# A change to a kernel

A Trainium2 kernel in Tile. Each change is traced through the code before it is run; then its result is given, and at the end why.

## The inputs

From the reference program:

~~~python
D_MODEL = 1024
BATCH = 1
SEQ = 256
DEPTH = 1
ATT_HEADS = 8
HEAD_DIM = 64
ATT_WIDTH = ATT_HEADS * HEAD_DIM
MOBA_BLOCK = 256
MOBA_TOPK = 3
Q_CHUNK = 64
ATT_SCALE = 1.0 / math.sqrt(HEAD_DIM)
SSM_WIDTH = D_MODEL // 2
SSM_GROUP = 16
SSM_GROUPS = SSM_WIDTH // SSM_GROUP
SSM_STATE = 64
DT_MIN = 1e-3
DT_MAX = 1e-1
D_FF = 2816
N_ADA = 9
EPS = 1e-6
NEG = -1e30
IN_SPLITS = [ATT_WIDTH, 2 * ATT_WIDTH, 3 * ATT_WIDTH, 3 * ATT_WIDTH + SSM_WIDTH,
             3 * ATT_WIDTH + SSM_WIDTH + D_MODEL]
IN_COLS = 3 * ATT_WIDTH + SSM_WIDTH + 2 * D_MODEL
kernel_name = "hybrid_moba_s5_macaron_adaln"
_first_inputs = setup_inputs
_narrow_inputs = setup_inputs
~~~

The reference program's inputs, by name, type and shape:

~~~text
x: float32 [1, 256, 1024]
c: float32 [1, 1024]
w_ada: float32 [1, 1024, 9216]
b_ada: float32 [1, 9216]
norm_ffn1: float32 [1, 1024]
w_ffn1_in: float32 [1, 1024, 5632]
w_ffn1_out: float32 [1, 2816, 1024]
norm_mix: float32 [1, 1024]
w_in: float32 [1, 1024, 4096]
lam_re: float32 [1, 32, 64]
lam_im: float32 [1, 32, 64]
log_dt: float32 [1, 32]
ssm_b_re: float32 [1, 32, 64, 16]
ssm_b_im: float32 [1, 32, 64, 16]
ssm_c_re: float32 [1, 32, 16, 64]
ssm_c_im: float32 [1, 32, 16, 64]
ssm_d: float32 [1, 512]
w_glu: float32 [1, 512, 512]
b_glu: float32 [1, 512]
w_br_att: float32 [1, 512, 1024]
w_br_ssm: float32 [1, 512, 1024]
w_out: float32 [1, 1024, 1024]
norm_ffn2: float32 [1, 1024]
w_ffn2_in: float32 [1, 1024, 5632]
w_ffn2_out: float32 [1, 2816, 1024]
norm_final: float32 [1024]
~~~

## The kernel

This version passes the check below. Parts that the changes do not touch are left out, as marked.

~~~python
import math
from collections import deque
from contextlib import ExitStack
import concourse.bass as bass
import concourse.tile as tile
from concourse import mybir
from concourse._compat import with_exitstack
from concourse.masks import make_identity
F32 = mybir.dt.float32
F32R = mybir.dt.float32r
I32 = mybir.dt.int32
AF = mybir.ActivationFunctionType
ALU = mybir.AluOpType
S = 256
D = 1024
FF = 2816
KD = D // 128
NPAIR = FF // 256
HEADS = 8
SCALE = 0.125
EPS = 1e-6
MAGIC = 12582912.0
NC4 = S // 4
NRAW = 4
LATE = 6
NSPLIT = 5
AHEAD = 4
FILL_DELAY = 4
PUMP = 1
MIX_ADA = (0, 0, 1, 1, 1, 1, 1, 1, 1, 1, 1, 1, 1, 1)
HOLD = 3
RAWS = 2
KTILES = 7
WARM = (10, 0, 2, 2, 4)
HOOKS = ((3, 6, 7, 9), (6, 9, 10, 11))
ORDERED = 2
E_ = mybir.EngineType
MAN = None
STREAMED = ("h_hi", "h_lo", "big0", "big1", "ssm_L", "ssm_Pr", "ssm_Pi")
FILL = (
    ("ones", "cols0", "ada0", "ada1", "ada2", "ada3", "ada4"),
    ("ident", "cols", "ada5", "ada6", "ada7", "ada8", "dq", "ldt"),
    ("sel", "hbglu", "dt", "mag", "ang", "si", "co", "a_r", "a_i"),
    ("rows1", "nf") + tuple(f"scr{i}" for i in range(7)),
)
PAD0 = 384
PADW = 32
WN = 128
@with_exitstack
def kernel_body(ctx, tc, T, out):
    nc = tc.nc
    parts = {}
    def part(name):
        parts[name] = ctx.enter_context(tc.tile_pool(name=name, bufs=1))
        return parts[name]
    part("const")
    place = {}
    for i in range(5):
        for t in (STREAMED if i == 0 else ()) + (f"a{i}",):
            place[t] = f"str{i}"
        for t in FILL[i] if i < 4 else ():
            place[t] = f"fill{i}"
    part("str0").tile([128, PAD0 // 4], F32, name="pad0")
    for i in range(5):
        if i:
            part(f"str{i}")
        if i < 4:
            part(f"fill{i}")
    part("wts").tile([128, PADW // 4], F32, name="padw")
    place.update(w_hi="wts", w_lo="wts")
    pool = part("pool")
    class Const:
        def tile(self, shape, dt, name):
            return parts[place.get(name, "const")].tile(shape, dt, name=name)
    const = Const()
    psum = ctx.enter_context(tc.tile_pool(name="psum", bufs=1, space=bass.MemoryType.PSUM))
    def bank(i):
        return psum.tile([128, 512], F32, tag=f"bank{i}", name=f"bank{i}")
    def sb(tag, shape, dt=F32, bufs=1, name=None):
        return parts[place.get(tag, "pool")].tile(shape, dt, tag=tag, name=name or tag, bufs=bufs)
    x, w_ada, w_in = T["x"], T["w_ada"][0], T["w_in"][0]
    NFF = FF // 128
    raw_items = []
    quanta = []
    def add_unit(view, srcs, halves):
        raw_items.append(("w", view, srcs))
        for f in halves:
            quanta.append((len(raw_items) - 1, f))
    def in_unit(w, c0):
        add_unit(
            [KD, 256], [(slice(None), w[:, c0:c0 + 256].rearrange("(k p) c -> p k c", p=128))],
            [lambda r: r[:, :, 0:128], lambda r: r[:, :, 128:256]],
        )
    def two_unit(w, c0, c1):
        add_unit(
            [KD, 256],
            [(slice(128 * i, 128 * i + 128), w[:, c:c + 128].rearrange("(k p) c -> p k c", p=128))
             for i, c in enumerate((c0, c1))],
            [lambda r: r[:, :, 0:128], lambda r: r[:, :, 128:256]],
        )
    def row_unit(w, k0):
        add_unit(
            [2, D], [(slice(None), w[k0 * 128:(k0 + 2) * 128, :].rearrange("(k p) c -> p k c", p=128))],
            [lambda r: r[:, 0:1, :], lambda r: r[:, 1:2, :]],
        )
    def ada_unit(v, j):
        raw_items.append(("a", [2, D], [(
            slice(None),
            w_ada[j * 256:(j + 1) * 256, v * D:(v + 1) * D].rearrange("(k p) c -> p k c", p=128),
        )], v, j))
    def ada_block(b):
        raw_items.append(("b", [KD, 256], [
            (slice(128 * n, 128 * n + 128),
             w_ada[:, v * D + b * 128:v * D + (b + 1) * 128].rearrange("(k p) c -> p k c", p=128))
            for n, v in enumerate((1, 0))
        ]))
    def ffn_plan(first):
        if first:
            pairs = [(first,)] + [(j, j + 1) for j in range(first + 1, NFF, 2)]
            outs = [2, 2, 4] + [2] * (len(pairs) - 3)
        else:
            pairs = [(j, j + 1) for j in range(0, NFF, 2)]
            outs = [0] + [2] * (len(pairs) - 1)
        plan, o = [], 0
        for p, n in zip(pairs, outs):
            plan.append(("in", p))
            for _ in range(min(n, NFF - HOLD - o)):
                plan.append(("out", o))
                o += 1
        while o < NFF - HOLD:
            plan.append(("out", o))
            o += 1
        return plan
    def ffn_units(w_gu, w_down, first, spread):
        spread = deque(spread)
        units = []
        if first:
            fc = first * 128
            for kb in range(KD):
                ada_block(kb)
                src = w_gu[kb * 128:(kb + 1) * 128, :].rearrange("p (g f) -> p g f", g=2)[:, :, 0:fc]
                raw_items.append(("s", kb, src))
                for n in range(2):
                    quanta.append((len(raw_items) - 1, lambda r, n=n: r[n]))
        for kind, a in ffn_plan(first) + [("out", o) for o in range(NFF - HOLD, NFF)]:
            if kind == "in":
                if len(a) == 2:
                    units.append(lambda a=a: in_unit(w_gu, a[0] * 128))
                    units.append(lambda a=a: in_unit(w_gu, FF + a[0] * 128))
                else:
                    units.append(lambda a=a: two_unit(w_gu, a[0] * 128, FF + a[0] * 128))
            elif a % 2 == 0:
                units.append(lambda a=a: row_unit(w_down, a))
        total, put, room = len(spread), 0, len(units) - 5
        for n, u in enumerate(units):
            u()
            while put < total and put * room < total * (n + 1):
                ada_unit(*spread.popleft())
                put += 1
    ffn_units(T["w_ffn1_in"][0], T["w_ffn1_out"][0], KTILES, [(v, j) for v in (2, 4, 3) for j in range(4)])
    mix_ada = deque((v, j) for v in (5, 7, 6) for j in range(4))
    def mix_sprinkle(n=1):
        for _ in range(n):
            if mix_ada:
                ada_unit(*mix_ada.popleft())
    def quarter_units(w, n):
        for j in range(n):
            add_unit(
                [4, 512], [(slice(None), w[:, j * 512:(j + 1) * 512].rearrange("(k p) c -> p k c", p=128))],
                [lambda r: r[:, :, 0:256], lambda r: r[:, :, 256:512]],
            )
    def v_units():
        for j in range(2):
            add_unit(
                [4, 512], [(slice(None), w_in[j * 512:(j + 1) * 512, 1024:1536].rearrange("(k p) c -> p k c", p=128))],
                [lambda r: r[:, 0:2, :], lambda r: r[:, 2:4, :]],
            )
    for n, c0 in enumerate((0, 256, 512, 768, 1536, 1792)):
        if n == 4:
            v_units()
        in_unit(w_in, c0)
        mix_sprinkle(MIX_ADA[n])
    for j in range(8):
        in_unit(w_in, 2048 + 256 * j)
        mix_sprinkle(MIX_ADA[6 + j])
    quarter_units(T["w_glu"][0], 1)
    quarter_units(T["w_br_att"][0], 2)
    quarter_units(T["w_br_ssm"][0], 2)
    for j in range(4):
        row_unit(T["w_out"][0], 2 * j)
    assert not mix_ada
    ffn_units(T["w_ffn2_in"][0], T["w_ffn2_out"][0], 0, [(8, j) for j in range(4)])
    state = {"loaded": 0, "split": 0, "q": 0, "bank": 3}
    done = set()
    raw_tiles = {}
    split_tiles = {}
    acc = {}
    pe_fill = deque()
    held = {}
    def load():
        while state["loaded"] < len(raw_items):
            i = state["loaded"]
            item = raw_items[i]
            own = item[0] == "s"
            ring = held.setdefault(own, [])
            size = 4 if own else NRAW
            if len(ring) >= size and ring[-size] not in done:
                break
            ring.append(i)
            if own:
                slot, src = item[1] % 4, item[2]
                fc = src.shape[2]
                if slot < 2:
                    r = [sb(f"a{1 + 2 * slot + n}", [128, 1, fc]) for n in range(2)]
                    for n in range(2):
                        nc.sync.dma_start(out=r[n], in_=src[:, n:n + 1, :])
                else:
                    g = sb(f"ssm_G{slot - 2}", [128, 2, fc])
                    nc.sync.dma_start(out=g, in_=src)
                    r = [g[:, n:n + 1, :] for n in range(2)]
            else:
                a, b = item[1]
                r = sb("raw", [128, 2048], bufs=NRAW)[:, 0:a * b].rearrange("p (a b) -> p a b", a=a)
# ... lines 224 to 227 left out
    def consume_ada(i):
# ... lines 229 to 233 left out
        for k in range(2):
            cs = csil[:, 2 * j + k, 0:1]
            if j == 0 and k == 0:
                nc.vector.tensor_scalar(a, r[:, k, :], cs, None, op0=ALU.mult)
            else:
                nc.vector.scalar_tensor_tensor(out=a, in0=r[:, k, :], scalar=cs, in1=a, op0=ALU.mult, op1=ALU.add)
        if j == 3:
            ada_done(v)
    def finish(i):
        done.add(i)
        load()
    def run_ada(i):
        while i < len(raw_items) and raw_items[i][0] == "a" and i not in done:
            consume_ada(i)
            finish(i)
            i += 1
    def split_hi(k):
        i, view = quanta[k]
        r = view(raw_tiles[i])
        a, b = r.shape[1:]
        hi = sb("w_hi", [128, 1024], F32R, bufs=NSPLIT)[:, 0:a * b].rearrange("p (a b) -> p a b", a=a)
        nc.scalar.copy(hi, r)
        state["split"] += 1
        return k, r, hi
    def split_lo(k, r, hi):
        i = quanta[k][0]
        a, b = r.shape[1:]
        lo = sb("w_lo", [128, 1024], F32R, bufs=NSPLIT)[:, 0:a * b].rearrange("p (a b) -> p a b", a=a)
        nc.vector.tensor_tensor(out=lo, in0=r, in1=hi.bitcast(F32), op=ALU.subtract)
        split_tiles[k] = (hi, lo)
        if k + 1 == len(quanta) or quanta[k + 1][0] != i:
            raw_tiles.pop(i)
            finish(i)
            run_ada(i + 1)
    def ensure_split(q):
        while state["split"] <= min(q, len(quanta) - 1) and quanta[state["split"]][0] in raw_tiles:
            split_lo(*split_hi(state["split"]))
    def fill(force=False):
        if pe_fill and (force or pe_fill[0][0] <= state["q"]):
            pe_fill.popleft()[1]()
    def nextq(ahead=AHEAD):
        q = state["q"]
        state["q"] += 1
        ensure_split(q + ahead)
        assert q in split_tiles
        return split_tiles.pop(q)
    def mm3(o, st, mv, first, last):
        nc.tensor.matmul(o, st[0], mv[0], start=first, stop=False)
        nc.tensor.matmul(o, st[0], mv[1], start=False, stop=False)
        nc.tensor.matmul(o, st[1], mv[0], start=False, stop=last)
    rows = [const.tile([n, 128], F32, name=f"rows{i}") for i, n in enumerate((8, 80, 56))]
# ... lines 285 to 291 left out
    def small_loads():
        r0 = 0
        for nm in ("lam_re", "lam_im"):
            nc.gpsimd.dma_start(out=rows[2][r0:r0 + 16, :], in_=T[nm][0].rearrange("(i g) p -> i (g p)", g=2))
            r0 += 16
        for nm, n in (("norm_mix", 8), ("norm_ffn2", 8), ("ssm_d", 4), ("b_glu", 4)):
            nc.gpsimd.dma_start(out=rows[2][r0:r0 + n, :], in_=T[nm].rearrange("o (k p) -> (o k) p", p=128))
            r0 += n
        nc.gpsimd.dma_start(out=ldt2, in_=T["log_dt"].rearrange("o (i g) -> (o g) i", g=2))
    ones = const.tile([128, 128], F32, name="ones")
    nc.vector.memset(ones, 1.0)
    one1 = ones[:, 0:1]
    mhalf = const.tile([128, 2], F32, name="mhalf")
    nc.vector.memset(mhalf, -0.5)
    ident = const.tile([128, 128], F32, name="ident")
    make_identity(nc, ident)
    csil = const.tile([128, KD, 32], F32, name="csil")
    nc.gpsimd.memset(csil, 0.0)
    xT = const.tile([128, KD, S], F32, name="xT")
    ldt2 = const.tile([2, 16], F32, name="ldt2")
    sel = const.tile([2, 2, 64], F32, name="sel")
    cols0 = const.tile([128, 80], F32, name="cols0")
    cols = const.tile([128, 56], F32, name="cols")
    bada = cols0[:, 0:72].rearrange("p (v k) -> p v k", k=KD)
    ldt = const.tile([128, 16], F32, name="ldt")
    norm_cols = {1: cols0[:, 72:80], 4: cols[:, 32:40], 7: cols[:, 40:48]}
    hbglu = const.tile([128, 4], F32, name="hbglu")
    dq = const.tile([128, 16], F32, name="dq")
    lam_r, lam_i = cols[:, 0:16], cols[:, 16:32]
    def small_inputs():
        p = bank(7)
        nc.tensor.transpose(p[:, 0:56], rows[2], ident[0:56, 0:56])
        nc.tensor.matmul(p[:, 64:80], sel.rearrange("k a b -> k (a b)"), ldt2, start=True, stop=True)
        nc.vector.tensor_copy(cols, p[:, 0:56])
        nc.vector.tensor_copy(ldt, p[:, 64:80])
        nc.vector.tensor_scalar(hbglu, cols[:, 52:56], 0.5, None, op0=ALU.mult)
        dv = dq.rearrange("p (j n) -> p j n", n=4)
        for n in range(4):
            nc.scalar.copy(dv[96:128, :, n], cols[32 * n:32 * n + 32, 48:52])
    ada = {v: const.tile([128, KD], F32, name=f"ada{v}") for v in range(9)}
    def ada_cols(v, p, ks):
        o, b, g = ada[v][:, ks], bada[:, v, ks], norm_cols[v][:, ks] if v in norm_cols else None
        if len(p.shape) == 3:
            o, b, g = (z if z is None else z.rearrange("p (q n) -> p q n", n=2) for z in (o, b, g))
        if v in norm_cols:
            nc.vector.scalar_tensor_tensor(out=o, in0=p, scalar=1.0, in1=b, op0=ALU.add, op1=ALU.add)
            nc.vector.tensor_tensor(out=o, in0=o, in1=g, op=ALU.mult)
        else:
            nc.vector.tensor_tensor(out=o, in0=p, in1=b, op=ALU.add)
            if v % 3 == 2:
                nc.vector.tensor_scalar(o, o, 0.5, None, op0=ALU.mult)
    def spacer():
        p = bank(state["bank"])
        nc.tensor.transpose(p[:, 0:8], rows[0], ident[0:8, 0:8])
    def ada_done(v):
        a = acc.pop(v)
        def sums():
            p = bank(state["bank"])
            for q in range(4):
                nc.tensor.matmul(
                    p[32 * q:32 * q + 32, 0:256], ones[:, 0:32], a[:, q * 256:(q + 1) * 256], start=True, stop=True,
                    tile_position=(0, 32 * q),
                )
            rs = sb("ada_rows", [128, 256])
            nc.scalar.copy(rs, p[:, 0:256])
            pe_fill.appendleft((state["q"] + 1, lambda: turn_rows(rs)))
        def turn_rows(rs):
            p = bank(state["bank"])
            for n in range(2):
                nc.tensor.transpose(p[:, n * 128:n * 128 + 128], rs[:, n * 128:(n + 1) * 128], ident)
            ada_cols(v, p[:, 0:256].rearrange("p (n q c) -> p q n c", n=2, q=4)[:, :, :, 0], slice(0, KD))
            pe_fill.append((state["q"] + 2, spacer))
        pe_fill.append((state["q"] + FILL_DELAY, sums))
# ... lines 365 to 378 left out
    def ada_block_cols(b):
        a = block_sb.pop(b)
        p = bank(7)
        for n in range(2):
            nc.tensor.matmul(p[:, n:n + 1], a[:, n * 128:(n + 1) * 128], one1, start=True, stop=True)
        ks = slice(b, b + 1)
        ada_cols(1, p[:, 0:1], ks)
        ada_cols(0, p[:, 1:2], ks)
    def rstd_of(sums):
        r = sb("rstd", [128, 4], bufs=2)
        nc.vector.tensor_scalar(r[:, 0:2], sums, 1.0 / D, EPS, op0=ALU.mult, op1=ALU.add)
        nc.gpsimd.tensor_tensor(out=r[:, 2:4], in0=r[:, 0:2], in1=mhalf, op=ALU.pow)
        return r[:, 2:4]
    def rstd_rows(r, p):
        dg = sb("diag", [128, S])
        nc.vector.tensor_tensor(
            out=dg.rearrange("p (t c) -> p t c", t=2), in0=ident.unsqueeze(1).to_broadcast([128, 2, 128]),
            in1=r.unsqueeze(2).to_broadcast([128, 2, 128]), op=ALU.mult,
        )
        nc.tensor.matmul(p[:, 0:S], ones, dg, start=True, stop=True)
        return p[:, 0:S]
    def new_h():
        return sb("h_hi", [128, KD, S], F32R), sb("h_lo", [128, KD, S], F32R)
    def make_h(h, l, rb, ks):
        A, B = ada[3 * l + 1], ada[3 * l]
        pend = []
        def low():
            k, t = pend.pop(0)
            nc.vector.scalar_tensor_tensor(
                out=h[1][:, k, :], in0=t, scalar=B[:, k:k + 1], in1=h[0][:, k, :].bitcast(F32),
                op0=ALU.add, op1=ALU.subtract,
            )
        for k in ks:
# ... lines 412 to 417 left out
            if len(pend) > 1:
                low()
        while pend:
            low()
    def hk(h, k):
        return h[0][:, k, :], h[1][:, k, :]
    def tile_b(o, w, h, nk, c0=0):
        hi, lo = w
        for k in range(nk):
            mm3(o, (hi[:, k, c0:c0 + 128], lo[:, k, c0:c0 + 128]), hk(h, k), k == 0, k == nk - 1)
    def out_banks():
        bs = [bank(4 + j) for j in range(4)]
        return [bs[j // 2][:, (j % 2) * S:(j % 2) * S + S] for j in range(KD)]
    def proj_mm(ob, w, a, j, first, last):
        mm3_o = ob[j]
        wj = (w[0][:, 0, j * 128:(j + 1) * 128], w[1][:, 0, j * 128:(j + 1) * 128])
        nc.tensor.matmul(mm3_o, wj[0], a[0], start=first and j % 2 == 0, stop=False)
        nc.tensor.matmul(mm3_o, wj[0], a[1], start=False, stop=False)
        nc.tensor.matmul(mm3_o, wj[1], a[0], start=False, stop=last and j % 2 == 1)
    def tail_group(g, ob, ws, acts, gate):
        js = (2 * g, 2 * g + 1)
        for n in range(HOLD):
            for j in js:
                proj_mm(ob, ws[n], acts[n], j, False, n == HOLD - 1)
        def add():
            for j in js:
                nc.vector.scalar_tensor_tensor(
                    out=xT[:, j, :], in0=ob[j], scalar=gate[:, j:j + 1], in1=xT[:, j, :], op0=ALU.mult, op1=ALU.add
                )
        return add
    def add_to(o, a):
        nc.vector.tensor_tensor(out=o, in0=o, in1=a, op=ALU.add)
    def square(g, sq):
        nc.scalar.activation(sq, xT[:, 2 * g:2 * g + 2, :], AF.Square)
    def token_sums(p, parts, first=True, last=True):
        for n, z in enumerate(parts):
            for t in range(2):
                nc.tensor.matmul(
                    p[:, t:t + 1], z[:, t * 128:(t + 1) * 128], one1, start=(first and n == 0 and t == 0),
                    stop=(last and n == len(parts) - 1 and t == 1),
                )
        return p[:, 0:2]
    def proj_tail(ob, ws, acts, gate, each):
        sq = sb("h_lo", [128, KD // 2, 2, S])
        for g in range(KD // 2):
            tail_group(g, ob, ws, acts, gate)()
            each(g)
            square(g, sq[:, g])
            if g == 2:
                add_to(sq[:, 0], sq[:, 1])
                add_to(sq[:, 0], sq[:, 2])
        add_to(sq[:, 0], sq[:, 3])
        return lambda: [sq[:, 0, n, :] for n in range(2)]
    def final_tail(ob, ws, acts, gate, each):
        total, sq = sb("silu", [128, 2, S]), sb("act_f", [128, 2, S])
        for g in range(2):
            tail_group(g, ob, ws, acts, gate)()
            square(g, sq if g else total)
            each(g)
        add_to(total, sq)
        with tc.manual_schedule():
            p = bank(2)
            for g in range(2, 4):
                add = tail_group(g, ob, ws, acts, gate)
                if g == 3:
                    token_sums(p, [total[:, n, :] for n in range(2)], True, False)
                add()
                sq = sb(f"a{g}", [128, 2, S])
# ... lines 486 to 489 left out
                if g == 2:
                    last = sq
            r = rstd_of(token_sums(p, [sq[:, n, :] for n in range(2)], False, True))
            each(2)
            each(3)
        return r
    XW = S + 2
    def raw_rows(l, first_tag):
        A, B = ada[3 * l + 1], ada[3 * l]
# ... lines 499 to 506 left out
        def each(g):
            for n in range(2):
                j = 2 * g + n
                hi, lo = xg[g][:, n, 0, 0:S], xg[g][:, n, 1, 0:S]
                nc.scalar.activation(hi, xT[:, j, :], AF.Copy, scale=A[:, j:j + 1])
                stt(lo, xT[:, j, :], A[:, j:j + 1], hi.bitcast(F32), ALU.mult, ALU.subtract)
        return xg, each
    def raw_pair(xg, bs, ahead=AHEAD, mid=None, late=None):
        w = [nextq(ahead)]
        if mid:
            mid()
        w.append(nextq(ahead))
        for k in range(KD):
            if late and k == LATE:
                late()
            for (hi, lo), b in zip(w, bs):
                x_hi, x_lo = xg[k // 2][:, k % 2, 0], xg[k // 2][:, k % 2, 1]
                mm3(b[:, 0:XW], (hi[:, k, :], lo[:, k, :]), (x_hi, x_lo), k == 0, k == KD - 1)
    turn = ExitStack()
    def act_tile(g):
        return sb(f"a{g % 5}", [128, 2, 2, S], F32R)
    def ffn_evac(dst, pg, pu, f):
        hi, lo = dst[:, :, 0, :], dst[:, :, 1, :]
        nc.scalar.activation(f, pg, AF.Silu)
        nc.vector.tensor_tensor(out=f, in0=f, in1=pu, op=ALU.mult)
        nc.scalar.copy(hi, f)
        nc.vector.tensor_tensor(out=lo, in0=f, in1=hi.bitcast(F32), op=ALU.subtract)
    def evac_tile(g):
        return sb(("silu", "act_f")[g % 2], [128, 2, S])
    def ffn(h, gate, first, step, each, prepare=None, raw=None, final=False):
        acts = {}
        ng = 0 if first else 4
        raws = 0 if first else 2 * RAWS
        if first:
            pb = [bank(b) for b in range(first)]
            for kb in range(KD):
                order = ExitStack()
                if kb < ORDERED:
                    order.enter_context(tc.manual_schedule(engines=MAN))
                w = [nextq(1), nextq(0)]
                for n in range(2):
                    his, los = (z[:, 0] for z in w[n])
                    passes = ((his, 0), (his, 1), (los, 0))
                    for m in range(first * 3):
                        b, y = (m % first, m // first) if kb < ORDERED else divmod(m, 3)
                        if m % 3 == 0:
                            i = n * first + m // 3
# ... lines 554 to 558 left out
                        nc.tensor.matmul(
                            pb[b][:, n * S:(n + 1) * S], z[:, b * 128:(b + 1) * 128], h[hl][:, kb, :],
                            start=(kb == 0 and n == 0 and y == 0), stop=(kb == KD - 1 and n == 1 and y == 2),
                        )
                order.close()
            for b in range(first):
                if b % 2 == 0:
                    at, ev = act_tile(ng), evac_tile(ng)
                    ng += 1
                d = at[:, b % 2:b % 2 + 1]
                p3 = pb[b].rearrange("p (a b) -> p a b", a=2)
                ffn_evac(d, p3[:, 0:1, :], p3[:, 1:2, :], ev[:, b % 2:b % 2 + 1, :])
                acts[b] = (d[:, 0, 0, :], d[:, 0, 1, :])
        ob = None
        for kind, a in ffn_plan(first):
            if kind == "in":
                if a[0] < raws:
                    at = act_tile(ng)
                    ng += 1
                    raw(a[0] // 2, at)
                    for i, j in enumerate(a):
                        acts[j] = (at[:, i, 0, :], at[:, i, 1, :])
                    continue
                pg, pu = bank(0), bank(1)
                for p in (pg, pu):
                    for n in range(len(a)):
                        tile_b(p[:, n * S:(n + 1) * S], nextq(), h, KD)
                        step()
                at = act_tile(ng)
                ng += 1
                n = len(a)
# ... lines 590 to 600 left out
        while pe_fill:
            fill(True)
        ws = [nextq(ahead=NSPLIT - 1 - i) for i in range(HOLD)]
        each = each()
        if not final:
            turn.enter_context(tc.manual_schedule())
        return (final_tail if final else proj_tail)(
            ob, ws, [acts[NFF - HOLD + i] for i in range(HOLD)], gate, each
        )
    P16 = [128, 16]
    ssm = {}
    prep_ok = [True]
    def small(name, shape=P16):
        return const.tile(list(shape), F32, name=name)
    scr_n = iter(range(1000))
    def tt(o, a, b, op):
        nc.vector.tensor_tensor(out=o, in0=a, in1=b, op=op)
    def stt(o, a, s, b, op0, op1):
        nc.vector.scalar_tensor_tensor(out=o, in0=a, scalar=s, in1=b, op0=op0, op1=op1)
    def ts1(o, a, s0, op0, s1=None, op1=None):
        if op1 is None:
            nc.vector.tensor_scalar(o, a, s0, None, op0=op0)
        else:
            nc.vector.tensor_scalar(o, a, s0, s1, op0=op0, op1=op1)
    def scratch(n):
        return [const.tile(P16, F32, name=f"scr{next(scr_n)}") for _ in range(n)]
    def exp_exact(o, a):
        t, k, r, p = scratch(4)
        ts1(r, a, 88.0, ALU.min, -87.0, ALU.max)
        yield
        ts1(t, r, 1.0 / math.log(2.0), ALU.mult, MAGIC, ALU.add)
# ... lines 632 to 649 left out
    PI_A = 3.140625
    PI_B = 0.0009670257568359375
    PI_C = 6.277114152908325e-07
# ... lines 653 to 684 left out
    def together(*gens):
        gens = list(gens)
        while gens:
            for g in list(gens):
                if next(g, gens) is gens:
                    gens.remove(g)
                else:
                    yield
    def cmul(o_r, o_i, a_r, a_i, b_r, b_i, tmp):
        tt(o_r, a_r, b_r, ALU.mult)
        tt(tmp, a_i, b_i, ALU.mult)
        yield
        tt(o_i, a_r, b_i, ALU.mult)
        tt(o_r, o_r, tmp, ALU.subtract)
        yield
        tt(tmp, a_i, b_r, ALU.mult)
        tt(o_i, o_i, tmp, ALU.add)
        yield
    def csq(o_r, o_i, a_r, a_i):
        t, = scratch(1)
        tt(t, a_i, a_i, ALU.mult)
        stt(o_i, a_r, 2.0, a_i, ALU.mult, ALU.mult)
        tt(o_r, a_r, a_r, ALU.mult)
        tt(o_r, o_r, t, ALU.subtract)
    b_buf = sb("kT", [128, 3, 16, 16])
    b_raw, ptmp = [b_buf[:, 0], b_buf[:, 1]], b_buf[:, 2]
    pc_buf = sb("qT", [128, 4, 16, 16])
    pcs = [[pc_buf[:, 2 * i], pc_buf[:, 2 * i + 1]] for i in range(2)]
    c_raw = [sb(n, [128, 4, 2, 64]) for n in ("ssm_Pr", "ssm_Pi")]
    def ssm_loads():
        for i, nm in enumerate(("ssm_b_re", "ssm_b_im")):
            nc.sync.dma_start(out=b_raw[i], in_=T[nm][0].rearrange("(i g) p c -> (g p) i c", g=2))
        for i, nm in enumerate(("ssm_c_re", "ssm_c_im")):
            nc.sync.dma_start(out=c_raw[i][:, :, 0, :], in_=T[nm][0].rearrange("(j g) c p -> (g c) j p", g=8))
            nc.gpsimd.tensor_copy(c_raw[i][:, :, 1, :], c_raw[i][:, :, 0, :])
    def bc(a, n):
        return a.unsqueeze(2).to_broadcast([128, 16, n])
    Gp = [sb(f"big{i}", [128, 16, 4, 2, 16]) for i in range(2)]
    def ssm_prep():
# ... lines 724 to 755 left out
        R = sb("ssm_R", [128, 16, NC4])
        yield
        yield
        nc.scalar.copy(R, bc(mag, NC4))
        nc.gpsimd.memset(R[:, :, 0:1], 0.0)
        ssm["R"] = R
        yield
        pw = pcs
        def place(dst, tau, srcs):
            for d, s in zip(dst, srcs):
                for g in range(2):
                    nc.scalar.copy(d[64 * g:64 * g + 64, :, tau, g, :], s[64 * g:64 * g + 64])
# ... lines 768 to 782 left out
        for i in range(2):
# ... lines 784 to 789 left out
            for g in range(2):
                rs = slice(64 * g, 64 * g + 64)
                for d in (Cc[i][rs], Cm[i][rs, :, g, :]):
                    nc.scalar.activation(d, pv[rs, :, g, :], AF.Copy, scale=-1.0 if i else 1.0)
            yield
        G = [sb(f"ssm_G{i}", [128, 16, 128]) for i in range(2)]
        for i in range(2):
            for q in range(4):
# ... lines 798 to 806 left out
                yield
        ssm["G"] = G
        p = bank(2)
        for j in range(4):
# ... lines 811 to 826 left out
        L = ssm_L
        pq = p.rearrange("p (i c) -> p i c", c=32)
        k0 = sb("ssm_U", [128, 16, 32])
        hi = slice(96, 128)
        tt(k0[hi], ident[hi, 96:128].unsqueeze(1).to_broadcast([32, 16, 32]),
           dq[hi].unsqueeze(2).to_broadcast([32, 16, 32]), ALU.mult)
        tt(k0[hi], k0[hi], pq[hi], ALU.add)
        for t0 in range(4):
            rs = slice(32 * t0, 32 * t0 + 32)
            for t1 in range(t0, 4):
                s = 3 - (t1 - t0)
                src = k0[hi] if s == 3 else pq[32 * s:32 * s + 32]
                nc.scalar.copy(L[rs, :, t1, :], src)
        ssm["L"] = L
        yield
        H = [sb(f"big{i}", [128, 16, 4, 2, 16]) for i in range(2)]
# ... lines 843 to 847 left out
        for n in range(4):
# ... lines 849 to 862 left out
            yield
        ssm["H"] = H
        E = [(si, co)]
        e_r, e_i = co, si
        for n in range(2):
            n_r, n_i = small(f"e{n}r"), small(f"e{n}i")
            csq(n_r, n_i, e_r, e_i)
            e_r, e_i = n_r, n_i
        Pr = sb("ssm_Pr", [128, 16, NC4])
        Pi = sb("ssm_Pi", [128, 16, NC4])
        tm = Cm[0].rearrange("p i g c -> p i (g c)")
        nc.gpsimd.memset(Pr[:, :, 0:1], 1.0)
        nc.gpsimd.memset(Pi[:, :, 0:1], 0.0)
        yield
        k = 1
        while k < NC4:
            yield from cmul(Pr[:, :, k:2 * k], Pi[:, :, k:2 * k], Pr[:, :, 0:k], Pi[:, :, 0:k],
                 bc(e_r, k), bc(e_i, k), tm[:, :, 0:k])
            k *= 2
            if k < NC4:
                n_r, n_i = small(f"e{k}kr"), small(f"e{k}ki")
                csq(n_r, n_i, e_r, e_i)
                e_r, e_i = n_r, n_i
            yield
        ssm["P"] = (Pr, Pi)
    dist = const.tile([128, S], F32, name="dist")
    def attn_consts():
        di = sb("h_t", [128, S], I32, bufs=3)
        nc.gpsimd.iota(di, pattern=[[-1, S]], base=128, channel_multiplier=1)
        nc.vector.tensor_copy(dist, di)
        nc.gpsimd.affine_select(
            out=dist, in_=dist, compare_op=ALU.is_ge, fill=1.0e32, base=128,
            pattern=[[-1, S]], channel_multiplier=1,
        )
    def prepare(kb, i):
        at = HOOKS[kb == 1]
        if i == at[0]:
            ada_block_mm(kb)
        if i == at[1]:
            ada_block_cols(kb)
            make_h(h, 0, rb0, (kb,))
        if i == at[2]:
            ensure_split(2 * kb)
        if i == at[3]:
            ensure_split(2 * kb + 1)
        if i > 2 and kb > 1:
            pump(1, True)
    start = ExitStack()
    start.enter_context(tc.manual_schedule())
    warm_p = bank(6)
    def warm(n):
        for _ in range(n):
            nc.tensor.matmul(warm_p[:, 0:WN], ones, ones[:, 0:1].to_broadcast([128, WN]), start=True, stop=True)
    warm(WARM[0])
    nc.scalar.activation(const.tile([128, 1], F32, name="act0"), one1, AF.Silu)
# ... lines 918 to 920 left out
    ss = const.tile([128, 2], F32, name="ss0")
    xb = [bank(j) for j in range(4)]
    def x_copy(j, engine):
        engine(xT[:, 2 * j:2 * j + 2, :].rearrange("p a b -> p (a b)"), xb[j])
# ... lines 925 to 940 left out
    rb0 = sb("at_bias", [128, S])
# ... lines 942 to 956 left out
    for g in Gp + Cm + [ssm_L]:
        nc.gpsimd.memset(g, 0.0)
    start.close()
    prep = ssm_prep()
    def step1():
        fill()
        pump(PUMP)
    def pump(n, early=False):
        for _ in range(n):
            if prep_ok[0] or not early:
                next(prep, None)
    xg = []
    def raw_start(l, first_tag):
        g, f = raw_rows(l, first_tag)
        xg[:] = g
        return f
    def scaled(o, p, rb, bias, c):
        nc.vector.tensor_tensor(out=o, in0=p[:, 0:S], in1=rb, op=ALU.mult)
        nc.vector.tensor_copy(bias[:, c:c + 1], p[:, S:S + 1])
    def norm_pair(total, b, bs):
        rb, p = sb("at_bias", [128, S]), bank(b)
        r = rstd_of(token_sums(p, total()))
        dg = sb("diag", [128, S])
        def mid():
            nc.vector.tensor_tensor(
                out=dg.rearrange("p (t c) -> p t c", t=2), in0=ident.unsqueeze(1).to_broadcast([128, 2, 128]),
                in1=r.unsqueeze(2).to_broadcast([128, 2, 128]), op=ALU.mult,
            )
        def late():
            nc.tensor.matmul(p[:, 256:512], ones, dg, start=True, stop=True)
            nc.scalar.copy(rb, p[:, 256:512])
        raw_pair(xg, bs, 2, mid, late)
        turn.close()
        return rb
    total = ffn(h, ada[2], KTILES, step1, lambda: raw_start(1, 2), prepare=prepare)
    qT = sb("qT", [128, 4, S])
    qb = sb("rawb", [128, 8])
    pairs = [[bank(0), bank(1)], [bank(4), bank(5)], [bank(6), bank(7)]]
    raw_pair(xg, pairs[0], 2)
    rb = norm_pair(total, 2, pairs[1])
    for _ in prep:
        pass
    kT = sb("kT", [128, 4, S])
    attn_consts()
    def raw_evac(n):
        for c in range(2):
            j = 2 * n + c
            t = sb("act_f", [128, 2, S])[:, c, :]
            scaled(t, pairs[n][c], rb, qb, j)
            nc.scalar.activation((qT, kT)[j // 4][:, j % 4, :], t, AF.Identity, bias=qb[:, j:j + 1])
    raw_evac(0)
    raw_pair(xg, pairs[2])
    raw_evac(1)
    pairs.append([bank(0), bank(1)])
    raw_pair(xg, pairs[3])
    raw_evac(2)
    raw_evac(3)
    h = new_h()
    make_h(h, 1, rb, range(KD))
    vb = [bank(2), bank(3)]
    vt = [sb(f"v{t}", [128, 512]) for t in range(2)]
    for q in range(4):
        w = nextq()
        for kk in range(2):
            k = 2 * q + kk
            for t in range(2):
                ts = slice(t * 128, (t + 1) * 128)
                mm3(vb[t], (h[0][:, k, ts], h[1][:, k, ts]), (w[0][:, kk, :], w[1][:, kk, :]), k == 0, k == KD - 1)
    for t in range(2):
        nc.scalar.copy(vt[t], vb[t])
    pe_fill.appendleft((0, spacer))
    U = sb("ssm_U", [128, 16, NC4 + 1])
    nc.gpsimd.memset(U[:, :, 0:1], 0.0)
    for j in range(4):
        p = bank(4 + j)[:, 0:S]
        tile_b(p, nextq(), h, KD)
        fill()
        pv = p.rearrange("p (c t) -> p t c", t=4)
        for n in range(4):
            for t in range(4):
                o = U[32 * t:32 * t + 32, 4 * j + n, 1:NC4 + 1]
                i_ = pv[32 * n:32 * n + 32, t, :]
                if t < 2:
                    nc.scalar.copy(o, i_)
                else:
                    nc.vector.tensor_copy(o, i_)
    S_b = {}
    def s_mm(f):
        S_b[f] = (bank(2), bank(3))
        for i in range(8):
            for n in range(2):
                nc.tensor.matmul(
                    S_b[f][n][:, i * 64:(i + 1) * 64], ssm["G"][n][:, 8 * f + i, :],
                    U[:, 8 * f + i, 0:NC4], start=True, stop=True,
                )
    Xs = {}
    scan_b = []
    def scan(f):
        Pr, Pi = (t[:, 8 * f:8 * f + 8, :] for t in ssm["P"])
        Rf = ssm["R"][:, 8 * f:8 * f + 8, :].rearrange("p a b -> p (a b)")
        sr, si = (b.rearrange("p (a b) -> p a b", a=8) for b in S_b[f])
        shp = [128, 8, NC4]
        ac = sb(f"a{f}", [128, 2] + shp[1:])
        a, c = ac[:, 0], ac[:, 1]
        if f == 0:
            scan_b.append(sb("a3", [128, 2] + shp[1:]))
        b = scan_b[0][:, f]
        flat = lambda z: z.rearrange("p a b -> p (a b)")
        tt(a, Pr, sr, ALU.mult)
        tt(b, Pi, si, ALU.mult)
        tt(a, a, b, ALU.add)
        tt(c, Pr, si, ALU.mult)
        tt(b, Pi, sr, ALU.mult)
        tt(c, c, b, ALU.subtract)
        yield
        z = sb("a2", [128, 2] + shp[1:])
        zr, zi = z[:, 0], z[:, 1]
        nc.vector.tensor_tensor_scan(out=flat(zr), data0=Rf, data1=flat(a), initial=0.0, op0=ALU.mult, op1=ALU.add)
        nc.vector.tensor_tensor_scan(out=flat(zi), data0=Rf, data1=flat(c), initial=0.0, op0=ALU.mult, op1=ALU.add)
        xr, xi = a, c
        tt(xr, Pr, zr, ALU.mult)
        yield
        tt(b, Pi, zi, ALU.mult)
        tt(xr, xr, b, ALU.subtract)
        tt(xi, Pr, zi, ALU.mult)
        tt(b, Pi, zr, ALU.mult)
        tt(xi, xi, b, ALU.add)
        Xs[f] = (xr, xi)
        yield
    Y_b = {}
    def y_mm(f, m):
        if m == 0:
            Y_b[f] = bank(2 + f)
        jj, t = divmod(m, 4)
        o = Y_b[f][:, jj * S + t * NC4:jj * S + (t + 1) * NC4]
        for y in range(3):
            for n in range(4):
                i = 4 * jj + n
                ii = 8 * f + i
                if y < 2:
                    st, mv = ssm["H"][y][:, ii, t].rearrange("p g c -> p (g c)"), Xs[f][y][:, i, :]
                else:
                    st, mv = ssm["L"][:, ii, t, :], U[:, ii, 1:NC4 + 1]
                nc.tensor.matmul(
                    o[32 * n:32 * n + 32], st, mv, start=(y == 0), stop=(y == 2), tile_position=(0, 32 * n)
                )
    yg = {}
    def gelu(f):
        if f == 0:
            yt = sb("a2", [128, 4, S])
            yg.update({j: yt[:, j, :] for j in range(4)})
        for j in range(2):
            nc.scalar.activation(
                yg[2 * f + j].rearrange("p (c t) -> p t c", t=4),
                Y_b[f][:, j * S:(j + 1) * S].rearrange("p (t c) -> p t c", t=4), AF.Gelu_apprx_tanh,
            )
    at_s = []
    sc_b = {}
    pn = {}
    ya = []
    pv_b = {}
    def qk_mm(hd):
        j, o = hd // 2, 64 * (hd % 2)
        p = bank(0)
        sc_b[hd] = p
        nc.tensor.matmul(p[:, 0:128], qT[o:o + 64, j, 0:128], kT[o:o + 64, j, 0:128], start=True, stop=True)
        nc.tensor.matmul(p[:, 128:384], qT[o:o + 64, j, 128:256], kT[o:o + 64, j, :], start=True, stop=True)
    def softmax(hd):
        p = sc_b.pop(hd)
        bt = sb("at_bias", [128, S])
        nc.scalar.mul(bt, dist, -(2.0 ** -(hd + 1)) / SCALE)
        if not at_s:
            at_s.append(sb("a4", [128, 2, 512]))
        s = at_s[0][:, hd % 2, 0:384]
        st = sb("at_st", [128, 8], bufs=2)
        e = sb("at_e", [128, 384], bufs=2)
        regs = [(slice(0, 128), slice(128, 256)), (slice(128, 384), slice(0, 256))]
        for n, (r, b) in enumerate(regs):
            nc.vector.tensor_tensor_reduce(
                out=s[:, r], in0=bt[:, b], in1=p[:, r], scale=1.0, scalar=-3.0e38,
                op0=ALU.add, op1=ALU.max, accum_out=st[:, n:n + 1],
            )
        nc.vector.tensor_scalar(st[:, 2:4], st[:, 0:2], -SCALE, None, op0=ALU.mult)
        for n, (r, b) in enumerate(regs):
            nc.scalar.activation(
                e[:, r], s[:, r], AF.Exp, bias=st[:, 2 + n:3 + n], scale=SCALE, accum_out=st[:, 4 + n:5 + n]
            )
        nc.vector.reciprocal(st[:, 6:8], st[:, 4:6])
        for n, (r, b) in enumerate(regs):
            nc.vector.tensor_scalar(e[:, r], e[:, r], st[:, 6 + n:7 + n], None, op0=ALU.mult)
        pn[hd] = e
    pts = {}
    def p_t(hd):
        e = pn.pop(hd)
        p = bank(1)
        for n in range(3):
            nc.tensor.transpose(p[:, n * 128:(n + 1) * 128], e[:, n * 128:(n + 1) * 128], ident)
        t = sb(("silu", "act_f")[hd % 2], [128, 384])
        nc.scalar.copy(t[:, 0:256], p[:, 0:256])
        nc.scalar.copy(t[:, 256:384], p[:, 256:384])
        pts[hd] = t
    def pv_mm(hd):
        if hd % 2 == 0:
            return
        j = hd // 2
        p = bank(7)
        pv_b[j] = p
        if not ya:
            ya.extend(sb(n, [128, 4, S], F32R) for n in ("ssm_Pr", "ssm_Pi"))
        for n in range(2):
            for i in (hd - 1, hd):
                o = 64 * (i % 2)
                cs = slice(i * 64, i * 64 + 64)
                if n == 0:
                    nc.tensor.matmul(p[o:o + 64, 0:256], vt[0][:, cs], pts[i][:, 0:256], start=True, stop=False)
                else:
                    nc.tensor.matmul(p[o:o + 64, 128:256], vt[1][:, cs], pts.pop(i)[:, 256:384], start=False, stop=True)
        if hd % 2 == 1:
            pp = pv_b.pop(j)[:, 0:S]
            nc.scalar.copy(ya[0][:, j, :], pp)
            nc.vector.tensor_tensor(out=ya[1][:, j, :], in0=pp, in1=ya[0][:, j, :].bitcast(F32), op=ALU.subtract)
    s_mm(0)
    sg = [scan(0), scan(1)]
    gt = [sb(f"ssm_G{i}", [128, KD, S]) for i in range(2)]
    events = {}
    state["bank"] = 1
    def at(n, f, *a):
        events.setdefault(n, []).append((f, a))
    for hd in range(8):
        n = 2 * hd - (hd > 6)
        at(n, qk_mm, hd)
        at(n, softmax, hd)
        at(n + 1, p_t, hd)
        at(n + 2, pv_mm, hd)
    for n in range(3):
        at(n, lambda: next(sg[0], None))
        at(n + 2, lambda: next(sg[1], None))
    at(1, s_mm, 1)
    narrow = deque((f, m) for f in range(2) for m in range(8))
    at(12, gelu, 0)
    at(13, gelu, 1)
    for n in range(16):
        g, j = divmod(n, 8)
        p = bank(4 + n % 3)[:, 0:S]
        hi, lo = nextq()
        for k in range(KD):
            mm3(p, (hi[:, k, :], lo[:, k, :]), hk(h, k), k == 0, k == KD - 1)
            if n > 5 and k % 3 == 1 and narrow:
                y_mm(*narrow.popleft())
        nc.scalar.activation(gt[g][:, j, :], p, AF.Tanh, scale=0.5)
        for f, a in events.get(n, []):
            f(*a)
        fill()
    yy = (sb("h_hi", [128, KD, S], F32R), sb("h_lo", [128, KD, S], F32R))
    yh = [y[:, 0:4, :] for y in yy]
    ys = [y[:, 4:8, :] for y in yy]
    for j in range(4):
        nc.scalar.copy(yh[0][:, j, :], yg[j])
        nc.vector.tensor_tensor(out=yh[1][:, j, :], in0=yg[j], in1=yh[0][:, j, :].bitcast(F32), op=ALU.subtract)
    def glu():
        for q in range(2):
            p = bank(2 + q)
            w = nextq()
            tgs = sb(f"a{q}", [128, 2, S])
            for c in range(2):
                tile_b(p[:, c * S:(c + 1) * S], w, yh, 4, c * 128)
            for c in range(2):
                j = 2 * q + c
                pp = p[:, c * S:(c + 1) * S]
                tg = tgs[:, c, :]
                nc.scalar.activation(tg, pp, AF.Tanh, bias=hbglu[:, j:j + 1], scale=0.5)
                stt(tg, tg, 1.0, yg[j], ALU.add, ALU.mult)
                nc.scalar.activation(ys[0][:, j, :], tg, AF.Copy, scale=0.5)
                stt(ys[1][:, j, :], tg, 0.5, ys[0][:, j, :].bitcast(F32), ALU.mult, ALU.subtract)
    glu()
    m1 = sb("big0", [128, KD, S])
    for q in range(4):
        p = bank(4 + q)
        w = nextq()
        for c in range(2):
            tile_b(p[:, c * S:(c + 1) * S], w, ya, 4, c * 128)
        fill()
        p3 = p.rearrange("p (a b) -> p a b", a=2)
        stt(m1[:, 2 * q:2 * q + 2, :], gt[0][:, 2 * q:2 * q + 2, :], 1.0, p3, ALU.add, ALU.mult)
    mg = (sb("big1", [128, KD, S], F32R), sb("ssm_L", [128, KD, S], F32R))
    for q in range(4):
        p = bank(4 + q)
        w = nextq()
        for c in range(2):
            tile_b(p[:, c * S:(c + 1) * S], w, ys, 4, c * 128)
        fill()
        p3 = p.rearrange("p (a b) -> p a b", a=2)
        js = slice(2 * q, 2 * q + 2)
        mt = sb(f"a{3 + q % 2}", [128, 2, S])
        stt(mt, gt[1][:, js, :], 1.0, p3, ALU.add, ALU.mult)
# ... lines 1252 to 1256 left out
    for k in range(KD - HOLD):
# ... lines 1258 to 1260 left out
        fill()
    while pe_fill:
        fill(True)
    ws = [nextq(ahead=NSPLIT - 1 - i) for i in range(HOLD)]
    ks = range(KD - HOLD, KD)
    each = raw_start(2, 0)
    turn.enter_context(tc.manual_schedule())
    total = proj_tail(ob, ws, [(mg[0][:, k, :], mg[1][:, k, :]) for k in ks], ada[5], each)
    fb = {}
    nc.sync.dma_start(out=rows[0], in_=T["norm_final"].rearrange("(k p) -> k p", p=128))
    nf = const.tile([128, KD], F32, name="nf")
    def final_gain():
        p = bank(3)
        nc.tensor.transpose(p[:, 0:KD], rows[0], ident[0:8, 0:8])
        nc.vector.tensor_copy(nf, p[:, 0:KD])
    pe_fill.append((state["q"] + 8, final_gain))
    def each(g):
        if g == 0:
            for t in range(2):
                for c in range(2):
                    fb[t, c] = bank((0, 1, 4, 5)[2 * t + c])
        for j in (2 * g, 2 * g + 1):
            z = sb("h_t", [128, S], bufs=3)
            nc.scalar.activation(z, xT[:, j, :], AF.Copy, scale=nf[:, j:j + 1])
            for t in range(2):
                nc.tensor.transpose(
                    fb[t, j // 4][:, (j % 4) * 128:(j % 4 + 1) * 128], z[:, t * 128:(t + 1) * 128], ident
                )
    h = new_h()
    rb = []
    def raw2(i, act):
        bg, bu = [bank(0), bank(1)], [bank(2), bank(3)]
        b = sb("rawc", [128, 4], bufs=2)
        raw_pair(xg, bg, 2 if i == 0 else AHEAD)
        if i == 0:
            rb.append(norm_pair(total, 6, bu))
        s, f = evac_tile(0), evac_tile(1)
        for c in range(2):
# ... lines 1299 to 1308 left out
        if i == RAWS - 1:
            make_h(h, 2, rb[0], range(KD))
    r = ffn(h, ada[8], 0, fill, lambda: each, raw=raw2, final=True)
    for t in range(2):
        o = sb(("ssm_Pr", "ssm_Pi")[t], [128, D])
        for c in range(2):
            cs = slice(c * 512, (c + 1) * 512)
            if t:
                nc.scalar.activation(o[:, cs], fb[t, c], AF.Copy, scale=r[:, t:t + 1])
            else:
                nc.vector.tensor_scalar(o[:, cs], fb[t, c], r[:, t:t + 1], None, op0=ALU.mult)
            nc.sync.dma_start(out=out[0, t * 128:(t + 1) * 128, cs], in_=o[:, cs])
_INS = ["x", "c", "w_ada", "b_ada", "norm_ffn1", "w_ffn1_in", "w_ffn1_out", "norm_mix", "w_in",
# ... lines 1322 to 1324 left out
_OUTS = [((1, 256, 1024), "float32")]
def kernel(**inputs):
# ... lines 1327 to 1333 left out
    for name in _INS:
        a = _np.ascontiguousarray(inputs[name])
        arrays[f"in_{name}_dram"] = a
        args[name] = nc.dram_tensor(f"in_{name}_dram", a.shape, _mybir.dt.from_np(a.dtype), kind="ExternalInput").ap()
    outs = []
    for i, (shape, dtype) in enumerate(_OUTS):
        dt = _mybir.dt.from_np(_np.dtype(dtype))
        outs.append(nc.dram_tensor(f"out_{i}_dram", shape, dt, kind="ExternalOutput").ap())
# ... lines 1342 to 1346 left out
~~~

## The check

Each version is built for the chip and then run in the instruction-level simulator with its race detector on. The run must end, and the outputs must be finite and agree with the reference within bounds. A version can fail by a data race, a semaphore race, a deadlock, NaN or inf, wrong values, a read of memory that it has not written, or a refusal by the build. The simulator fills memory that was never written with NaN and refuses most reads of bytes that still belong to an earlier tile. Tile gives a tile its slot at its first write; tiles of one tag take their slots in the order in which the code first writes them, while other ready work may be reordered; a deadlock over slots is found when the kernel is built.

## Change 1, to the kernel above

~~~diff
--- before.py
+++ after.py
@@ -27,7 +27,7 @@
 AHEAD = 4
 FILL_DELAY = 4
 PUMP = 1
-MIX_ADA = (0, 0, 1, 1, 1, 1, 1, 1, 1, 1, 1, 1, 1, 1)
+MIX_ADA = (0, 0, 1, 1, 1, 1, 0, 0, 0, 0, 1, 1, 1, 1)
 HOLD = 3
 RAWS = 2
 KTILES = 7
@@ -154,11 +154,13 @@
         total, put, room = len(spread), 0, len(units) - 5
         for n, u in enumerate(units):
             u()
-            while put < total and put * room < total * (n + 1):
+            while put < total and put * room < (
+                total * (n + 1) if total < 16 else max(12 * (n + 1), 20 * (n + 1) - 4 * room)
+            ):
                 ada_unit(*spread.popleft())
                 put += 1
-    ffn_units(T["w_ffn1_in"][0], T["w_ffn1_out"][0], KTILES, [(v, j) for v in (2, 4, 3) for j in range(4)])
-    mix_ada = deque((v, j) for v in (5, 7, 6) for j in range(4))
+    ffn_units(T["w_ffn1_in"][0], T["w_ffn1_out"][0], KTILES, [(v, j) for v in (2, 4, 3, 5) for j in range(4)])
+    mix_ada = deque((v, j) for v in (7, 6) for j in range(4))
     def mix_sprinkle(n=1):
         for _ in range(n):
             if mix_ada:
@@ -1025,6 +1027,8 @@
     for t in range(2):
         nc.scalar.copy(vt[t], vb[t])
     pe_fill.appendleft((0, spacer))
+    gates = ExitStack()
+    gates.enter_context(tc.manual_schedule(engines={E_.PE}))
     U = sb("ssm_U", [128, 16, NC4 + 1])
     nc.gpsimd.memset(U[:, :, 0:1], 0.0)
     for j in range(4):
@@ -1115,12 +1119,15 @@
     pn = {}
     ya = []
     pv_b = {}
-    def qk_mm(hd):
-        j, o = hd // 2, 64 * (hd % 2)
-        p = bank(0)
-        sc_b[hd] = p
-        nc.tensor.matmul(p[:, 0:128], qT[o:o + 64, j, 0:128], kT[o:o + 64, j, 0:128], start=True, stop=True)
-        nc.tensor.matmul(p[:, 128:384], qT[o:o + 64, j, 128:256], kT[o:o + 64, j, :], start=True, stop=True)
+    def qk_mm(j):
+        for i in range(2):
+            sc_b[2 * j + i] = bank(6 * i)
+        for c, r in ((slice(0, 128), slice(0, 128)), (slice(128, 384), slice(128, 256))):
+            for i in range(2):
+                o = 64 * i
+                nc.tensor.matmul(
+                    sc_b[2 * j + i][:, c], qT[o:o + 64, j, r], kT[o:o + 64, j, 0:r.stop], start=True, stop=True
+                )
     def softmax(hd):
         p = sc_b.pop(hd)
         bt = sb("at_bias", [128, S])
@@ -1182,31 +1189,39 @@
     state["bank"] = 1
     def at(n, f, *a):
         events.setdefault(n, []).append((f, a))
-    for hd in range(8):
-        n = 2 * hd - (hd > 6)
-        at(n, qk_mm, hd)
-        at(n, softmax, hd)
-        at(n + 1, p_t, hd)
-        at(n + 2, pv_mm, hd)
+    qk_mm(0)
+    for i in range(2):
+        softmax(i)
+    at(2, s_mm, 1)
     for n in range(3):
         at(n, lambda: next(sg[0], None))
         at(n + 2, lambda: next(sg[1], None))
-    at(1, s_mm, 1)
+    for j in range(4):
+        n = 3 * j + (j > 0)
+        for i in range(2):
+            at(n + 3 + i, p_t, 2 * j + i)
+            at(n + 5, pv_mm, 2 * j + i)
+    for j in range(1, 4):
+        n = 3 * j + 1
+        at(n, qk_mm, j)
+        for i in range(2):
+            at(n, softmax, 2 * j + i)
     narrow = deque((f, m) for f in range(2) for m in range(8))
-    at(12, gelu, 0)
-    at(13, gelu, 1)
+    at(11, gelu, 0)
+    at(14, gelu, 1)
     for n in range(16):
         g, j = divmod(n, 8)
-        p = bank(4 + n % 3)[:, 0:S]
+        p = bank(4 + n % 2)[:, 0:S]
         hi, lo = nextq()
         for k in range(KD):
             mm3(p, (hi[:, k, :], lo[:, k, :]), hk(h, k), k == 0, k == KD - 1)
-            if n > 5 and k % 3 == 1 and narrow:
+            if n > 7 and k % 3 == 1 and narrow:
                 y_mm(*narrow.popleft())
         nc.scalar.activation(gt[g][:, j, :], p, AF.Tanh, scale=0.5)
         for f, a in events.get(n, []):
             f(*a)
         fill()
+    gates.close()
     yy = (sb("h_hi", [128, KD, S], F32R), sb("h_lo", [128, KD, S], F32R))
     yh = [y[:, 0:4, :] for y in yy]
     ys = [y[:, 4:8, :] for y in yy]
~~~

### Trace

1. Hunks in order.
 - `MIX_ADA`: eight ones instead of twelve.
 - `ffn_units`: a new pacing rule for 16 or more spread items. `v=5` moves from `mix_ada` to the first FFN's spread.
 - `gates` ExitStack: `tc.manual_schedule(engines={E_.PE})` from before `U` to after the 16-trip loop.
 - `qk_mm(j)`: takes a pair of heads, on banks 0 and 6.
 - Events: `qk_mm(0)` and softmax 0 and 1 run before the loop, `s_mm(1)` moves from event 1 to event 2, and p_t, pv_mm and gelu are re-timed.
 - Gate matmul banks: `4 + n % 2` instead of `4 + n % 3`.
 - `y_mm` starts at n > 7.
 - `gates.close()` follows the loop.

2. Counts of the ada items. `mix_ada` has 2 × 4 = 8 entries, and the new tuple sums to 4 + 4 = 8, so `assert not mix_ada` holds. In the first FFN, `ffn_plan(7)` has one single and seven pairs. That gives 1 + 14 input units and 11 even `out` units, so 26 units and `room` = 21.
 - First trip, n=0: 0 < 12, put 1; 21 < 12 is false.
 - Middle, n+1=12: max(144, 156) = 156 and 7·21 = 147, so the eighth item goes in.
 - Sixteenth item: 15·21 = 315 < 20·20 − 84 = 316 at n+1=20.
 All 16 are placed, one per unit at most. The four `v=2` items end at n+1=6, well before the tail uses `ada[2]`.

3. Is the accumulator reused before `sums` reads it? `v=4` ends at n+1=12 and `v=3` starts at 13. `v=3` ends at 16 and `v=5` starts at 17. The gap is one unit, two quanta, against `FILL_DELAY` = 4. The accumulator's tile call is in the left-out part of `consume_ada`, so its `bufs` cannot be read. In the old mix section `v=5` was followed by `v=7` one unit later, the same distance, also without a PE order. In the new mix section `v=7` ends with the unit at 1792 and `v=6` starts after the fifth 2048-unit, ten quanta later. No fault can be shown here.

4. Does `v=7` clash on a bank? Unit 1792 is fully split by the last `nextq()` of the V loop. `sums` then gets threshold q+4 and is issued by the `fill()` of the U loop's j=3, with `state["bank"]` still 3. `s_mm(0)` then opens `bank(3)`. The only other reader of the sums tile is `nc.scalar.copy(rs, p[:, 0:256])`, which precedes it in the code and needs nothing later. `turn_rows` comes at n=0 on bank 1, before `p_t(0)` at n=3. This closes.

5. `qk_mm(j)` by hand, j=0. `sc_b[0] = bank(0)` and `sc_b[1] = bank(6)`. Columns 0:128 take q rows 0:128 and k columns 0:128. Columns 128:384 take q rows 128:256 and k columns 0:256, as `r.stop` is 256. These are the old shapes. The two row groups write different banks, so the row-tile collision that the Trainium skill's PSUM page warns of does not arise. Bank 6 has left the gate rotation.

6. Event order for softmax. p_t(0) is at 3 and p_t(1) at 4, registered before qk_mm(1) and softmax(2), softmax(3) at 4. So both `at_e` slots have their last reads written before they are reused. pv_mm(0) and pv_mm(1) at 5 precede p_t(2) at 7, so `silu` and `act_f` are free by then. Last pair, j=3: n=10, p_t(6) at 13, p_t(7) at 14, pv_mm at 15, inside the loop.

7. `y_mm` at n > 7 for k = 1, 4, 7: three per trip. n=8..12 give 15, and n=13 gives the sixteenth. The eighth, (0,7), falls at n=10, before `gelu(0)` at 11; (1,7) at n=13 precedes `gelu(1)` at 14. scan(1) makes its first step at event 2 after `s_mm(1)`, registered first in that event, so `S_b[1]` exists.

8. Slots crossing the loop. `gt = [sb(f"ssm_G{i}", [128, KD, S]) ...]` shares tag and one slot with `G = [sb(f"ssm_G{i}", [128, 16, 128]) ...]`; each is 2048 floats per partition. When is G free? `s_mm(f)` reads `ssm["G"][n][:, 8 * f + i, :]` for f=0 and f=1, so its last accessor is `s_mm(1)`, now at event 2. The first write of `gt[0]` is the n=0 tanh, `nc.scalar.activation(gt[g][:, j, :], p, AF.Tanh, scale=0.5)`. That write cannot get the slot until `s_mm(1)` has run.

9. The trips with that fact.
 - n=0: matmuls into bank 4. The tanh waits for slot `ssm_G0`.
 - n=1: matmuls into bank 5. The tanh writes the same `gt[0]` tile and waits as well.
 - n=2: `bank(4 + 2 % 2)` is bank 4 again, with one buffer. Its first matmul needs the n=0 tile released, which needs the n=0 tanh.
 - event 2: `s_mm(1)`, written after the n=2 matmuls.

10. Can the PE run `s_mm(1)` ahead of the n=2 matmuls? In the old code it could, and it did not need to. `s_mm(1)` stood at event 1, and bank 4 came back only at n=3, so G was released before any gate bank was reused. Now the section is inside `manual_schedule(engines={E_.PE})`, which fixes the PE's order as written. The n=2 matmul stands at the head and waits for the n=0 tanh. That tanh waits for G's slot, and G waits for `s_mm(1)`, behind the same matmul. The cycle is closed on the PE.

11. Is there a way around? G and gt[0] cannot coexist, since `sb` defaults to `bufs=1`. The n=0 tanh is the only reader of the n=0 bank tile. `s_mm(1)` itself needs only banks 2 and 3, freed by the first step of scan(0) at event 0, so nothing but the PE order holds it back. The cycle does not depend on the timing of other engines.

12. Remaining: `engines={E_.PE}` is a set where the shown code passes `MAN`, which is None. Whether the builder accepts a set is not in the printed lines, and neither is the body of `manual_schedule`. The nesting is clean, as `turn.close()` in `norm_pair` precedes `gates` and `gates.close()` precedes the next `turn.enter_context`.

13. Weighing. The ada pacing, attention timing and Y order all close. The first and certain fault, given a strict PE order, is the slot cycle bank 4 → tanh(0) → `ssm_G0` → `s_mm(1)` → PE order → bank 4. It would be found when the kernel is built. The doubt left is whether the manual schedule is a strict order or only a preference. The forecast is a deadlock.

Verdict before the run: it deadlocks (chance of passing: 17 in 100).

### Result

The version deadlocked.

~~~text
DeadlockException: Deadlock detected!
Tile ssm_G0_3716 (needed by I-3778, InstActivation from kernel.py::1220) is waiting for a slot of tag 'ssm_G0' (without tag= or offset=, a tile's tag is its name) of pool 'pool' (bufs=1); all of that tag's slots are held by ssm_G0_1428.
Tile bank4_3828 (needed by I-3833, InstMatmult from kernel.py::283) is waiting for a slot of tag 'bank4' (without tag= or offset=, a tile's tag is its name) of pool 'psum' (bufs=1); all of that tag's slots are held by bank4_3749.
Tile w_hi_3891 (needed by I-3892, InstTensorCopy from kernel.py::257) is waiting for a slot of tag 'w_hi' (without tag= or offset=, a tile's tag is its name) of pool 'wts' (bufs=5); all of that tag's slots are held by w_hi_3600, w_hi_3645, w_hi_3750, w_hi_3793, w_hi_3829.
Tile at_bias_3993 (needed by I-3994, InstActivation from kernel.py::1134) is waiting for a slot of tag 'at_bias' (without tag= or offset=, a tile's tag is its name) of pool 'pool' (bufs=1); all of that tag's slots are held by at_bias_3981.
Tile raw_4015 (needed by I-4016, InstDMACopy from kernel.py::227) is waiting for a slot of tag 'raw' (without tag= or offset=, a tile's tag is its name) of pool 'pool' (bufs=4); all of that tag's slots are held by raw_3485, raw_3557, raw_3797, raw_4010.
If the tiles on a line above must be live at the same time, raise bufs= for their tag or give some of them another tag.
  line 1357, in kernel: with _tile.TileContext(nc) as tc:
~~~

## Trying a fix

Step 10 found this cycle: ssm_G0_3716 is `gt[0]`, blocked by ssm_G0_1428 (G); bank4_3828, the n=2 gate bank, is blocked by bank4_3749 from n=0. `at(2, s_mm, 1)` set it off: G's last reader must precede the n=2 matmuls in PE order.

~~~diff
--- before.py
+++ after.py
@@ -1193,5 +1193,5 @@
     for i in range(2):
         softmax(i)
-    at(2, s_mm, 1)
+    at(1, s_mm, 1)
     for n in range(3):
         at(n, lambda: next(sg[0], None))
~~~

At event 1 the PE has used only banks 4 and 5 for gates, so `s_mm(1)` runs before bank 4 returns and G is released. Its banks 2 and 3 are freed by scan(0)'s first step at event 0, and scan(1) still starts at event 2. The softmax for head 5 is written before `p_t(3)`, which frees its `at_e` slot, but nothing ahead of `p_t(3)` needs that softmax. A hidden wait in the left-out ada code remains possible. Chance of passing: 83 in 100.

The patched version passed the check.

The run confirms that `at(1, s_mm, 1)` ends the deadlock; it was not run on a chip. This cures the fault by placing the work so that the slot can be released, with the fixed PE order kept. It gives up one line, the move of `s_mm(1)` to event 2. The left-out ada code caused no failure.

## Why change 1 failed

The rule is that a one-slot tag must be released before its next tile can be written, and a fixed engine order may not place the releasing read behind an instruction that waits for that write. The message states the slot waits; the strict PE order is inferred from `tc.manual_schedule(engines={E_.PE})` and borne out by the patch, which changes only where `s_mm(1)` stands in the code.

Before the change, event 1 put `s_mm(1)` ahead of the first return of a gate bank, and this loop had no fixed PE order.

On a chip. The build stops while the instructions are being ordered, so no program exists and nothing reaches a chip.

The trace in hindsight. The forecast was right. Steps 8 to 10 decided it, and the message names both slots.

Step 6 is false: "both `at_e` slots have their last reads written before they are reused". That holds for softmax 2 and 3. But `softmax(5)` is at event 7 while `p_t(3)`, reading the slot it takes, is at event 8; `softmax(7)` at 10 likewise precedes `p_t(5)` at 11. The patched version keeps that order and passed, so it does not stop the build: the later softmax can wait for its slot, and nothing ahead of that `p_t` on the PE needs it.

Step 3 rested on the left-out accumulator tile, and the pass showed no fault there. Step 12's doubt is settled: the set was accepted and ordering reached the deadlock.

To carry over. When a kernel fixes an engine's order over a loop with rotating one-slot tiles, find the trip at which each slot returns. Check that every instruction of that engine which the previous tile's release waits for, here through a shared tag, is written before the first instruction of that engine that needs the slot again.
